# A change to a kernel

A Trainium2 kernel in raw Bass. Each change is traced through the code before it is run; then its result is given, and at the end why.

## The inputs

From the reference program:

~~~python
D_MODEL = 1024
BATCH = 1
SEQ = 512
DEPTH = 2
GRID_W = 64
CTX_LEN = 256
N_HEADS_TOTAL = 16
HEAD_DIM = D_MODEL // N_HEADS_TOTAL
N_HEADS_A = 4
N_KV_A = 2
N_HEADS_B = 4
DIFF_DIM = HEAD_DIM // 2
N_HEADS_C = 4
N_KV_C = 2
N_HEADS_D = 4
MIX_WIDTH = (N_HEADS_A + N_HEADS_B + N_HEADS_C + N_HEADS_D) * HEAD_DIM
Q_BLOCK = 128
WINDOW = 128
NA_ROWS = 8
NA_COLS = 16
ROPE_BASE = 10000.0
N_EXPERTS = 16
D_EXPERT = 1024
CAPACITY_FACTOR = 2
EPS = 1e-6
NEG_INF = -1e30
PROJ_WIDTHS = (
    N_HEADS_A * HEAD_DIM, N_KV_A * HEAD_DIM, N_KV_A * HEAD_DIM,
    N_HEADS_B * HEAD_DIM, N_HEADS_B * HEAD_DIM, N_HEADS_B * HEAD_DIM,
    N_HEADS_C * HEAD_DIM, N_KV_C * HEAD_DIM, N_KV_C * HEAD_DIM,
    N_HEADS_D * HEAD_DIM, N_HEADS_D * HEAD_DIM, N_HEADS_D * HEAD_DIM,
)
PROJ_DIM = sum(PROJ_WIDTHS)
SPLIT_POINTS = tuple(int(s) for s in np.cumsum(PROJ_WIDTHS)[:-1])
kernel_name = 'hybrid_dit_parallel_heads_ec_moe'
_drawn_inputs = setup_inputs
def setup_inputs(seed: int = 0) -> dict:
    key = jax.random.key(seed)
    ks = jax.random.split(key, 26)
    f32 = jnp.float32
    nrm = lambda k, shape, s: jax.random.normal(k, shape, f32) * s
    return {
        'x': nrm(ks[0], (BATCH, SEQ, D_MODEL), 1.0),
        'c': nrm(ks[1], (BATCH, D_MODEL), 1.0),
        'ctx': nrm(ks[2], (BATCH, CTX_LEN, D_MODEL), 1.0),
        'c_ctx': nrm(ks[3], (D_MODEL,), 1.0),
        'w_ada': nrm(ks[4], (DEPTH, D_MODEL, 6 * D_MODEL), 0.5 * D_MODEL ** -0.5),
        'b_ada': nrm(ks[5], (DEPTH, 6 * D_MODEL), 0.02),
        'g_pre_mix': 1.0 + nrm(ks[6], (DEPTH, D_MODEL), 0.05),
        'g_post_mix': 1.0 + nrm(ks[7], (DEPTH, D_MODEL), 0.05),
        'g_pre_ffn': 1.0 + nrm(ks[8], (DEPTH, D_MODEL), 0.05),
        'g_post_ffn': 1.0 + nrm(ks[9], (DEPTH, D_MODEL), 0.05),
        'w_in': nrm(ks[10], (DEPTH, D_MODEL, PROJ_DIM), D_MODEL ** -0.5),
        'w_out': nrm(ks[11], (DEPTH, MIX_WIDTH, D_MODEL), MIX_WIDTH ** -0.5),
        'q_gain_a': 1.0 + nrm(ks[12], (DEPTH, HEAD_DIM), 0.05),
        'k_gain_a': 1.0 + nrm(ks[13], (DEPTH, HEAD_DIM), 0.05),
        'lam_q1': nrm(ks[14], (DEPTH, DIFF_DIM), 0.1),
        'lam_k1': nrm(ks[15], (DEPTH, DIFF_DIM), 0.1),
        'lam_q2': nrm(ks[16], (DEPTH, DIFF_DIM), 0.1),
        'lam_k2': nrm(ks[17], (DEPTH, DIFF_DIM), 0.1),
        'subln_gain_b': 1.0 + nrm(ks[18], (DEPTH, HEAD_DIM), 0.05),
        'sink_c': nrm(ks[19], (DEPTH, N_HEADS_C), 0.5),
        'rpb_d': nrm(ks[20], (DEPTH, N_HEADS_D, 2 * NA_ROWS - 1, 2 * NA_COLS - 1), 0.5),
        'w_router': nrm(ks[21], (DEPTH, D_MODEL, N_EXPERTS), D_MODEL ** -0.5),
        'w_gate': nrm(ks[22], (DEPTH, N_EXPERTS, D_MODEL, D_EXPERT), D_MODEL ** -0.5),
        'w_up': nrm(ks[23], (DEPTH, N_EXPERTS, D_MODEL, D_EXPERT), D_MODEL ** -0.5),
        'w_down': nrm(ks[24], (DEPTH, N_EXPERTS, D_EXPERT, D_MODEL), D_EXPERT ** -0.5),
    }
def setup_inputs(seed=0):
    import zlib
    import numpy as np
    out = dict(_drawn_inputs(seed))
    spreads = {}
    factors = {'q_gain_a': 4.196, 'k_gain_a': 5.514, 'sink_c': 8.0}
    for name, (base, spread) in spreads.items():
        noise = np.random.default_rng([zlib.crc32(name.encode()), seed]).standard_normal(out[name].shape)
        drawn = base * np.exp(spread * noise) if base else spread * noise
        out[name] = jnp.asarray(drawn.astype(out[name].dtype))
    for name, factor in factors.items():
        out[name] = (out[name] * factor).astype(out[name].dtype)
    return out
~~~

## The kernel

This version passes the check below. Parts that the changes do not touch are left out, as marked.

~~~python
from contextlib import ExitStack
import math
import numpy as np
# ... lines 4 to 9 stand in the diff
AX_X = mybir.AxisListType.X
P = 128
D = 1024
KC = D // P
SEQ, CTX = 512, 256
NT, NC = (SEQ + CTX) // P, CTX // P
DEPTH = 2
HD = 64
GRID_W = 64
PROJ = 2560
NE = 16
# ... lines 21 to 23 left out
SCALE = HD ** -0.5
SCALE_B = (HD // 2) ** -0.5
# ... lines 26 to 36 stand in the diff
    return 0.8 - 0.6 * math.exp(-0.3 * l)
def rope_table():
    t = np.arange(SEQ)
    parts = []
    for dim in (HD, HD // 2):
        n = dim // 4
        inv = (np.float32(10000.0) ** (-np.arange(n, dtype=np.float32) / np.float32(n))).astype(np.float32)
        rows = (t // GRID_W).astype(np.float32)
        cols = (t % GRID_W).astype(np.float32)
        ang = np.concatenate([rows[:, None] * inv, cols[:, None] * inv], axis=-1).astype(np.float32)
        cos, sin = np.cos(ang), np.sin(ang)
# ... lines 48 to 108 stand in the diff
        for t in range(NT):
            for g in range(5):
                reads = not (g == 2 and l == DEPTH - 1 and t < NC)
# ... lines 112 to 122 left out
RAW_READ, P_LAST, SINKS = _counts()
# ... lines 124 to 127 left out
def hybrid_dit(nc, I, out, xn_dram, y_dram, rp_dram):
    with ExitStack() as ctx:
        def sb(name, shape, dt=F32):
            return ctx.enter_context(nc.sbuf_tensor(name, shape, dt))
        def sem(name):
            return ctx.enter_context(nc.semaphore(name))
        X = sb("X", [P, NT, D])
        ident = sb("ident", [P, P])
# ... lines 136 to 152 left out
        nlam = sb("nlam", [P, DEPTH])
        halfneg = sb("halfneg", [P, 8])
# ... lines 155 to 163 stand in the diff
                                **{x: s for x, s in zip(names[1:], shape[1:])})
            return v
        ada_ring = [at(80 + 16 * s, [KC, 512]) for s in range(3)]
        ada_row = [at(128 + 2 * s, [512], parts=2) for s in range(4)]
# ... lines 168 to 184 stand in the diff
        OT = [at(140 + 4 * s, [KC, P]) for s in range(2)]
        junk = at(148, [D])
        upd = at(152, [D])
# ... lines 188 to 193 stand in the diff
        hs = at(142, [D], parts=96)
        hsT = at(146, [KC, 96])
        sg = at(149, [2, 512], parts=96)
# ... lines 197 to 216 left out
        def pb(b, n=1):
            return ps[:, b:b + n, :].rearrange("p b n -> p (b n)")
# ... lines 219 to 236 left out
        s_prj = sem("s_prj")
        s_raw = sem("s_raw")
# ... lines 239 to 247 stand in the diff
        s_rpl = sem("s_rpl")
        s_bias = sem("s_bias")
        s_wout = sem("s_wout")
        s_sc = sem("s_sc")
        s_mx = sem("s_mx")
        s_ex = sem("s_ex")
# ... lines 254 to 289 left out
        s_w = [sem(f"s_w{s}") for s in range(RING)]
# ... lines 291 to 303 left out
        s_z = sem("s_z")
# ... lines 305 to 310 left out
        s_vlam = sem("s_vlam")
        s_ach = sem("s_ach")
# ... lines 313 to 318 stand in the diff
            return 0 if l < DEPTH - 1 else NC
        N_CLEAR = sum(NT - first_tile(l) for l in range(DEPTH))
        @block.sync
        def _(sp):
            def small(dst, src):
                sp.dma_start(dst, src).then_inc(s_in, 16)
# ... lines 325 to 329 left out
            def ada_load(n):
                if n >= 4:
                    sp.wait_ge(s_adat, n - 3)
# ... lines 333 to 361 left out
            for l in range(DEPTH):
                for t in range(NT - first_tile(l)):
                    sp.dma_start(y_dram[l][P * t:P * t + P, :], zero).then_inc(s_z, 16)
            for l in range(DEPTH):
                rows = LAYER_ROWS[l]
                if l == 0:
                    sp.wait_ge(s_z, 16 * N_CLEAR)
                sp.wait_ge(s_rpz, l + 1)
                sp.dma_start(rp[:, 48:79], I["rpb_d"][l].rearrange("h r c -> (h r) c")).then_inc(s_rpi, 16)
                sp.wait_ge(s_rpi, 16 * (l + 1))
                sp.dma_start(rp_dram[l].rearrange("c (r j) -> r c j", j=P),
                             rp.unsqueeze(1).broadcast_to([60, GRID_W, P])).then_inc(s_rpw, 16)
                sp.wait_ge(s_rpw, 16 * (l + 1))
                sp.wait_ge(s_prj, 5 * NT * (l + 1))
                for up in range(2):
                    for h in range(4):
# ... lines 378 to 384 stand in the diff
                wd = I["w_down"][l].rearrange("e (c p) n -> e p c n", p=P)
                def load_unit(e, part, slot):
                    if part < 4:
                        src = (wg, wu)[part % 2][e, :, :, 512 * (part // 2):512 * (part // 2) + 512]
                        dst = unit[slot].rearrange("p (c n) -> p c n", n=512)
                    else:
                        src = wd[e, :, 4 * (part - 4):4 * (part - 4) + 4, :]
# ... lines 392 to 409 stand in the diff
                        sp.dma_start(win[:, :, 512 * g:512 * g + 512],
                                     I["w_in"][l + 1].rearrange("(c p) n -> p c n", p=P)[:, :, 512 * g:512 * g + 512]
                                     ).then_inc(s_win[g], 16)
                sp.wait_ge(s_sct, 16 * NE * (l + 1))
                for n in rows:
                    t = ROW_TILES[n][1] - first_tile(l)
                    if n >= 2:
                        sp.wait_ge(s_yu, n - 1)
                    sp.dma_start(yrow[n % 2], y_dram[l][P * t:P * t + P, :]).then_inc(s_yl[n % 2], 16)
            for j, n in enumerate(LAYER_ROWS[DEPTH - 1]):
                sp.wait_ge(s_yu, n + 1)
                sp.dma_start(out[0, P * j:P * j + P, :], X[:, NC + j, :]).then_inc(s_out, 16)
            sp.wait_ge(s_out, 16 * (NT - NC))
        @block.gpsimd
        def _(pool):
            chain = [0]
            def link(ins):
                chain[0] += 1
                ins.then_inc(s_pch, 1)
                pool.wait_ge(s_pch, chain[0])
# ... lines 430 to 449 left out
            def inverse_root(dst, src, width, n_el, wait, done, value):
                pool.wait_ge(wait, value)
                link(pool.tensor_scalar(dst, src, 1.0 / width, EPS, ALU.mult, ALU.add))
                pool.tensor_tensor(dst, dst, halfneg[:, 0:n_el], ALU.pow).then_inc(done, 1)
            for l in range(DEPTH):
# ... lines 455 to 459 left out
                for t in range(NT):
                    n = NT * l + t
                    inverse_root(st[:, 8:14], st[:, 2:8], HD, 6, s_hss, s_hrs, n + 1)
# ... lines 463 to 468 stand in the diff
                        pool.wait_ge(s_on, n + 1)
                        inverse_root(st[:, 20:24], st[:, 16:20], HD, 4, s_bss, s_brs, n + 2)
# ... lines 471 to 477 left out
                M = 96 if l < DEPTH - 1 else CAP_X
# ... lines 479 to 508 left out
        def _(pe):
# ... lines 510 to 538 left out
            def gate_rows():
# ... lines 540 to 544 left out
                mm.then_inc(s_gm, 1)
                gate_no[0] += 1
            for l in range(DEPTH):
                def turn_rows(n):
                    pe.wait_ge(s_xn, n + 1)
                    if n:
                        pe.wait_ge(s_ht, n)
# ... lines 552 to 565 stand in the diff
                for t in range(NT):
                    n = NT * l + t
                    pe.wait_ge(s_ht, n + 1)
                    for g in range(5):
                        G = 5 * n + g
                        lo, hi = KV_SPAN[g] if only_kv(t) else (0, 512)
                        if t == 0:
                            pe.wait_ge(s_win[g], 16 * (l + 1))
                        if G >= 2:
                            pe.wait_ge(s_raw, G - 1)
                        for c in range(KC):
# ... lines 577 to 608 stand in the diff
                        src = Pb[(k - 1) % 4] if v["mixer"] == "B" else Pb[k % 4]
                        for j in range(v["nk"] // P):
                            mm = pe.transpose(pb(4 + j // 4)[:, P * (j % 4):P * (j % 4) + P], src[:, P * j:P * j + P], ident[:])
                        mm.then_inc(s_tn, 1)
                    for v in step["pv"]:
                        m = v["m"]
                        pe.wait_ge(s_ta, m + 1)
                        pe.wait_ge(s_tb, v["wide"])
                        if m >= 2:
# ... lines 618 to 624 stand in the diff
                for _ in range(2):
                    gate_rows()
                    pe.wait_ge(s_gb, gate_no[0])
                def turn_out(n):
                    t = ROW_TILES[n][1]
                    pe.wait_ge(s_on, n + 1)
                    if n:
                        pe.wait_ge(s_oc, n)
# ... lines 633 to 639 stand in the diff
                        turn_out(n + 1)
                    pe.wait_ge(s_oc, n + 1)
                    if n >= 2:
# ... lines 643 to 649 stand in the diff
                    pe.wait_ge(s_fxn, n + 1)
                    if n >= 2:
                        pe.wait_ge(s_fh, n - 1)
                        pe.wait_ge(s_fv, n - 1)
                    for c in range(KC):
                        mm = pe.transpose(pb(2 * (n % 2) + c // 4)[:, P * (c % 4):P * (c % 4) + P],
                                          fxn[n % 2][:, P * c:P * c + P], ident[:])
                    mm.then_inc(s_ft, 1)
                def turn_aff(n):
# ... lines 659 to 661 left out
                    pe.transpose(pb(6 + n % 2)[0:NE, 0:P], lg[:, n % 2, :], ident[:]).then_inc(s_lt, 1)
# ... lines 663 to 679 left out
                M = 96 if l < DEPTH - 1 else CAP_X
                pe.wait_ge(s_top, l + 1)
                pe.transpose(pb(4)[0:M, 0:NE], vals[:, 0:M], ident[0:NE, 0:NE])
                pe.transpose(pb(5)[0:M, 0:NE], idxf[:, 0:M], ident[0:NE, 0:NE]).then_inc(s_tt, 1)
                pe.wait_ge(s_tc, 2 * (l + 1))
                def turn_xe(e):
                    E = NE * l + e
                    pe.wait_ge(s_g[e % 2], 16 * (E // 2 + 1))
                    for half in range(2):
# ... lines 689 to 691 left out
                        for c in range(4 * half, 4 * half + 4):
                            mm = pe.transpose(pb(6 + half)[:, P * (c % 4):P * (c % 4) + M], xe[e % 2][0:M, P * c:P * c + P],
                                              ident[0:M, 0:M])
# ... lines 695 to 702 stand in the diff
                    if E:
                        pe.wait_ge(s_hs, 2 * (E - 1) + half + 1)
                    for c in range(KC):
                        mm = pe.matmul(pb(2 * half + part)[0:M, :], xeT[e % 2][:, c, 0:M], w[:, c, :],
                                       start=(c == 0), stop=(c == KC - 1))
                    mm.then_inc(s_wf, 1)
# ... lines 709 to 746 left out
        def _(act):
# ... lines 748 to 758 left out
            for l in range(DEPTH):
# ... lines 760 to 779 left out
                for t in range(NT):
                    n = NT * l + t
                    only_kv = l == DEPTH - 1 and t < NC
                    for g in range(5):
                        G = 5 * n + g
                        act.wait_ge(s_prj, G + 1)
                        if RAW_READ[G - 2] if G >= 2 else 0:
                            act.wait_ge(s_rawf, RAW_READ[G - 2])
                        for what, col, width, dst in GROUPS[g]:
                            if only_kv and what[0] == "q":
                                continue
                            src = pb(2 + G % 2)[:, col:col + width]
                            if what == "v":
                                ins = act.activation(V[:, t, dst:dst + width], src, ACT.Copy)
                            else:
                                ins = act.activation(raw[G % 2][:, col:col + width], src, ACT.Copy)
                        ins.then_inc(s_raw, 1)
                        if g == 1 and t + 1 < NT:
# ... lines 798 to 812 stand in the diff
                            act.activation(skx[:, k % 8:k % 8 + 1], sink8[:, l, u["h"]:u["h"] + 1], ACT.Exp,
                                           bias=nmx[:, k % 8:k % 8 + 1], scale=SCALE).then_inc(s_sk, 1)
                    for v in step["turn"]:
# ... lines 816 to 820 left out
                        act.activation(PT[m % 2][:, 0:w], pb(4)[:, 0:w], ACT.Copy).then_inc(s_ta, 1)
# ... lines 822 to 859 left out
                M = 96 if l < DEPTH - 1 else CAP_X
# ... lines 861 to 901 left out
        def _(dve):
            chain = [0]
            def link(ins):
                chain[0] += 1
                ins.then_inc(s_vch, 1)
                dve.wait_ge(s_vch, chain[0])
# ... lines 908 to 929 left out
            ins.then_inc(s_mod, 1)
# ... lines 931 to 936 left out
            dve.tensor_reduce(lams[:].rearrange("p l j -> p (l j)"), lamp[:].rearrange("p l j d -> p (l j) d"), AX_X,
                              ALU.add).then_inc(s_vlam, 1)
            dve.wait_ge(s_ach, 2)
            for l in range(DEPTH):
# ... lines 941 to 947 stand in the diff
                if q:
                    dve.wait_ge(s_gm, q)
                for c in range(KC):
                    ins = dve.tensor_scalar(diag[:, c, :], ident[:], gate[:, l, s, k, c:c + 1], None, ALU.mult)
                ins.then_inc(s_gd, 1)
                gate_no[0] += 1
            for l in range(DEPTH):
                rows = LAYER_ROWS[l]
                def normalise(n):
                    t = n - NT * l
                    dve.wait_ge(s_rs, n + 1)
# ... lines 959 to 1013 stand in the diff
                        if not work:
                            continue
                        dve.wait_ge(s_raw, G + 1)
                        r = raw[G % 2]
                        if g == 0:
                            lo = 256 if only_kv else 0
                            heads = slice(lo // HD, 6)
# ... lines 1021 to 1026 left out
                            dve.tensor_reduce(st[:, 2 + heads.start:8], n3, AX_X, ALU.add).then_inc(s_hss, 1)
# ... lines 1028 to 1030 left out
                            for j, (a, b) in enumerate(((0, 256), (256, 384))):
                                if a >= lo:
                                    v3 = tmp[0][:, a:b].rearrange("p (h d) -> p h d", d=HD)
                                    link(dve.tensor_tensor(v3, v3, qkgain[:, l, j, :].unsqueeze(1).broadcast_to(
# ... lines 1035 to 1060 stand in the diff
                            if u["right"]:
                                e = u["nk"]
                                link(dve.tensor_tensor(S[:, e - P:e], S[:, e - P:e], bandR[:], ALU.add))
# ... lines 1064 to 1068 left out
                        link(dve.tensor_reduce(nm, S[:, 0:u["nk"]], AX_X, ALU.max, negate=True))
                        if u["mixer"] == "C":
                            dve.tensor_scalar(nm, nm, nsink8[:, l, u["h"]:u["h"] + 1], SCALE, ALU.min, ALU.mult).then_inc(s_mx, 1)
# ... lines 1072 to 1081 stand in the diff
                        link(dve.tensor_tensor(rx[:, b:b + 1], rx[:, b:b + 1], nlam[:, l:l + 1], ALU.mult))
                        p0, p1 = Pb[(k - 1) % 4][:, 0:prev["nk"]], Pb[k % 4][:, 0:prev["nk"]]
                        link(dve.tensor_scalar(p1, p1, rx[:, b:b + 1], None, ALU.mult))
                        dve.scalar_tensor_tensor(p0, p0, rx[:, a:a + 1], p1, ALU.mult, ALU.add).then_inc(s_cb, 1)
                    for v in step["turn"]:
                        if v["nk"] > 512:
# ... lines 1088 to 1091 left out
                            dve.tensor_copy(PT[m % 2][:, 512:v["nk"]], pb(5)[:, 0:v["nk"] - 512]).then_inc(s_tb, 1)
# ... lines 1093 to 1184 left out
                M = 96 if l < DEPTH - 1 else CAP_X
# ... lines 1186 to 1228 left out
        return nc.dram_tensor(name, shape, F32, kind="Internal").ap()
# ... lines 1230 to 1235 left out
~~~

## The check

Each version is built for the chip and then run in the instruction-level simulator with its race detector on. The run must end, and the outputs must be finite and agree with the reference within bounds. A version can fail by a data race, a semaphore race, a deadlock, NaN or inf, wrong values, a read of memory that it has not written, or a refusal by the build. The simulator fills memory that was never written with NaN and refuses most reads of bytes that still belong to an earlier tile.

## Change 1, to the kernel above

~~~diff
--- before.py
+++ after.py
@@ -4,6 +4,7 @@
 import concourse.bass as bass
 from concourse import mybir
 F32 = mybir.dt.float32
+F32R = mybir.dt.float32r
 U32 = mybir.dt.uint32
 ALU = mybir.AluOpType
 ACT = mybir.ActivationFunctionType
@@ -26,11 +27,11 @@
 INV_SCALE = 1.0 / SCALE
 KiB = 256
 GROUPS = [
-    [("qa", 0, 256, 0), ("ka", 256, 128, 1024), ("v", 384, 128, 0)],
-    [("qb", 0, 256, 256), ("kb", 256, 256, 1152)],
+    [("qa", 0, 256, 0), ("ka", 256, 128, 0), ("v", 384, 128, 0)],
+    [("qb", 0, 256, 256), ("kb", 256, 256, 128)],
     [("v", 0, 256, 128), ("qc", 256, 256, 512)],
-    [("kc", 0, 128, 1408), ("v", 128, 128, 384), ("qd", 256, 256, 768)],
-    [("kd", 0, 256, 1536), ("v", 256, 256, 512)],
+    [("kc", 0, 128, 384), ("v", 128, 128, 384), ("qd", 256, 256, 768)],
+    [("kd", 0, 256, 512), ("v", 256, 256, 512)],
 ]
 KV_SPAN = [(256, 512), (256, 512), (0, 256), (0, 256), (0, 512)]
 def lam_init(l):
@@ -48,61 +49,71 @@
         parts += [np.repeat(cos, 2, axis=1), np.stack([-sin, sin], axis=-1).reshape(SEQ, dim)]
     return np.concatenate(parts, axis=1).astype(np.float32)
 def attention_plan():
-    scores, values = [], []
+    entries, scores, values, steps = [], [], [], []
+    turned = 0
+    def turn(l, t, x):
+        nonlocal turned
+        entries.append(dict(turn=True, l=l, t=t, mixer="ABCD"[x], x=x, no=turned, slot=len(entries),
+                            before=len(scores)))
+        turned += 1
+        part.append(entries[-1])
     for l in range(DEPTH):
-        for t in range(0 if l < DEPTH - 1 else NC, NT):
+        part = []
+        tiles = range(0 if l < DEPTH - 1 else NC, NT)
+        order = [(t, x) for t in tiles for x in range(4)]
+        turn(l, *order[0])
+        for at, (t, x) in enumerate(order):
             i = t - NC
-            for mixer in "ABCD":
-                for h in range(4):
-                    for c in range(2 if mixer == "B" else 1):
-                        u = dict(l=l, t=t, i=i, mixer=mixer, h=h, c=c, k=len(scores))
-                        if i < 0:
-                            u["segs"], u["vt"] = [(0, 0, 256)], [0, 1]
-                        elif mixer == "C":
-                            first, n = max(i - 1, 0), 3 if 0 < i < NT - NC - 1 else 2
-                            u["segs"] = [(0, 0, 256), (256, CTX + P * first, 256)]
-                            if n == 3:
-                                u["segs"].append((512, CTX + P * (first + 2), P))
-                            u["vt"] = [0, 1] + [NC + first + j for j in range(n)]
-                            u["left"] = i > 0
-                            u["right"] = i < NT - NC - 1
-                        else:
-                            u["segs"], u["vt"] = [(0, 0, 512), (512, 512, 256)], list(range(NT))
-                        u["nk"] = len(u["vt"]) * P
-                        if mixer in "AC":
-                            u["half"], u["qp"] = h // 2, (0 if mixer == "A" else 4) + h % 2
-                            u["kp"] = 0 if mixer == "A" else 3
-                            u["vcol"] = (0 if mixer == "A" else 384) + HD * (h // 2)
-                        else:
-                            u["half"], u["qp"] = h % 2, (2 if mixer == "B" else 6) + h // 2
-                            u["kp"] = (1 if mixer == "B" else 4) + h // 2
-                            u["vcol"] = (128 if mixer == "B" else 512) + HD * h
-                        u["ocol"] = 256 * "ABCD".index(mixer) + HD * h
-                        scores.append(u)
-                        if mixer != "B" or c == 1:
-                            u["m"] = len(values)
-                            values.append(u)
+            mixer, no = "ABCD"[x], turned - 1
+            for h in range(4):
+                for c in range(2 if mixer == "B" else 1):
+                    u = dict(turn=False, l=l, t=t, i=i, mixer=mixer, h=h, c=c, k=len(scores), slot=len(entries),
+                             q=no)
+                    if i < 0:
+                        u["segs"], u["vt"] = [(0, 0, 256)], [0, 1]
+                    elif mixer == "C":
+                        first, n = max(i - 1, 0), 3 if 0 < i < NT - NC - 1 else 2
+                        u["segs"] = [(0, 0, 256), (256, CTX + P * first, 256)]
+                        if n == 3:
+                            u["segs"].append((512, CTX + P * (first + 2), P))
+                        u["vt"] = [0, 1] + [NC + first + j for j in range(n)]
+                        u["left"] = i > 0
+                        u["right"] = i < NT - NC - 1
+                    else:
+                        u["segs"], u["vt"] = [(0, 0, 512), (512, 512, 256)], list(range(NT))
+                    u["nk"] = len(u["vt"]) * P
+                    u["kv"] = (0, 2, 6, 8)[x] + (h // 2 if mixer in "AC" else h)
+                    u["ocol"] = 256 * x + HD * h
+                    scores.append(u)
+                    entries.append(u)
+                    part.append(u)
+                    if mixer != "B" or c == 1:
+                        u["m"] = len(values)
+                        values.append(u)
+                    if (h, c) == (1, 0) and at + 1 < len(order):
+                        turn(l, *order[at + 1])
+        steps.append(part)
     wide = diffs = 0
     for v in values:
         wide += v["nk"] > 512
         v["wide"] = wide
         diffs += v["mixer"] == "B"
         v["diffs"] = diffs
-    steps = []
-    for l in range(DEPTH):
-        mine = [u for u in scores if u["l"] == l]
-        part = [dict(score=u, turn=[], pv=[]) for u in mine] + [dict(score=None, turn=[], pv=[]) for _ in range(4)]
+    out = []
+    for l, part in enumerate(steps):
+        rows = [dict(entry=u, turn=[], pv=[]) for u in part] + [dict(entry=None, turn=[], pv=[]) for _ in range(4)]
+        base = part[0]["slot"]
         for v in values:
             if v["l"] == l:
                 lag = 3 if v["mixer"] == "B" else 2
-                part[v["k"] - mine[0]["k"] + lag]["turn"].append(v)
-                part[v["k"] - mine[0]["k"] + lag + 1]["pv"].append(v)
-        steps.append(part)
-    return scores, values, steps
-SCORES, VALUES, STEPS = attention_plan()
-for _part in STEPS:
-    for _no, _step in enumerate(_part):
-        _step["no"] = _no
+                rows[v["slot"] - base + lag]["turn"].append(v)
+                rows[v["slot"] - base + lag + 1]["pv"].append(v)
+        for no, row in enumerate(rows):
+            row["no"] = no
+        out.append(rows)
+    return entries, scores, values, out
+ENTRIES, SCORES, VALUES, STEPS = attention_plan()
+TURNS = [e for e in ENTRIES if e["turn"]]
 def _counts():
     raw_read, done = [], 0
     for l in range(DEPTH):
@@ -155,9 +166,13 @@
         st = sb("st", [P, 64])
         wr = sb("wr", [P, KC, NE])
         arena = sb("arena", [P, 170 * KiB])
-        def at(kib, shape, dt=None, parts=P):
+        base = nc.lookup_mloc(arena).addr
+        def at(kib, shape, parts=P, rounded=None):
             n = int(np.prod(shape))
-            v = arena[0:parts, int(kib * KiB):int(kib * KiB) + n]
+            if rounded:
+                v = nc.alloc_sbuf_tensor_at(rounded, [P, n], F32R, offset=base + int(kib * 1024))[0:parts, 0:n]
+            else:
+                v = arena[0:parts, int(kib * KiB):int(kib * KiB) + n]
             if len(shape) > 1:
                 names = "abcd"[:len(shape)]
                 v = v.rearrange(f"p ({' '.join(names)}) -> p {' '.join(names)}",
@@ -168,17 +183,22 @@
         crow, crow2 = at(0, [D], parts=2), at(4, [D], parts=2)
         grow = at(8, [D], parts=8)
         win = at(0, [KC, PROJ])
-        qT = at(80, [8, NT * P])
-        kT = at(104, [6, NT * P])
+        Qrows = at(80, [NT, D])
+        Krows = at(104, [NT, 768])
         V = at(122, [NT, 768])
         xn = at(140, [D])
         hT = [at(144 + 4 * s, [KC, P]) for s in range(2)]
         raw = [at(152 + 2 * s, [512]) for s in range(2)]
         tmp = [at(156 + 2 * s, [512]) for s in range(3)]
-        qk = at(162, [1792])
         rpbT = at(0, [4, 14, GRID_W])
-        wout = at(16, [KC, D])
-        Ost = at(48, [NT, D])
+        Kst = at(14, [12, NT * P], rounded="Kst")
+        Qst = [at(50 + 4 * s, [2, 4, P], rounded=f"Qst{s}") for s in range(2)]
+        Qd_r = [at(58 + 4 * s, [2, 512], rounded=f"Qd{s}") for s in range(2)]
+        Qd = [v.bitcast(F32) for v in Qd_r]
+        Kd_r = [at(66 + 6 * s, [12, P], rounded=f"Kd{s}") for s in range(2)]
+        Kd = [v.bitcast(F32) for v in Kd_r]
+        wout = [at(x, [D]) for x in (104, 108, 112, 116, 66, 70, 74, 0)]
+        Ost = Qrows
         Pb = [at(140 + 3 * s, [768]) for s in range(4)]
         PT = [at(152 + 3 * s, [768]) for s in range(2)]
         rp = at(169.5, [P], parts=60)
@@ -188,6 +208,7 @@
         diag = at(156, [KC, P])
         GB = at(160, [2, D])
         RING = 8
+        SLOT = (1, 2, 3, 0, 4, 5, 6, 7)
         unit = [at(16 * s, [4096]) for s in range(RING)]
         xe = [at(128 + 4 * s, [D], parts=96) for s in range(2)]
         xeT = [at(136 + 3 * s, [KC, 96]) for s in range(2)]
@@ -239,9 +260,11 @@
         s_rawf = sem("s_rawf")
         s_hss = sem("s_hss")
         s_hrs = sem("s_hrs")
-        s_qk = sem("s_qk")
-        s_qkt = sem("s_qkt")
-        s_qkc = sem("s_qkc")
+        s_kd = sem("s_kd")
+        s_kt = sem("s_kt")
+        s_kc = sem("s_kc")
+        s_qh = sem("s_qh")
+        s_ql = sem("s_ql")
         s_rpi = sem("s_rpi")
         s_rpz = sem("s_rpz")
         s_rpw = sem("s_rpw")
@@ -313,6 +336,11 @@
         s_pch = sem("s_pch")
         block = ctx.enter_context(nc.Block())
         n_small = [0]
+        def paired(q, mixer):
+            d = HD // 2 if mixer == "B" else HD
+            q = q.rearrange("p (h d) -> p h d", d=d)
+            return (q.unsqueeze(2).broadcast_to([P, 256 // d, 2, d]),
+                    lambda v: v.rearrange("p (h r d) -> p h r d", r=2, d=d))
         def kind(t):
             return 0 if t < NC else 1
         def first_tile(l):
@@ -378,7 +406,9 @@
                         src = bass.AP(rp_dram.tensor, l * GRID_W * 60 * P + 63 + P * (15 * h + 1 - up),
                                       [[60 * P - 1, GRID_W], [P, 14], [1, GRID_W]])
                         sp.dma_start(rpbT[64 * up:64 * up + 64, h], src).then_inc(s_rpl, 16)
-                sp.dma_start(wout, I["w_out"][l].rearrange("(c p) n -> p c n", p=P)).then_inc(s_wout, 16)
+                sp.wait_ge(s_kc, NT * (l + 1))
+                for c in range(7):
+                    sp.dma_start(wout[c], I["w_out"][l][P * c:P * c + P, :]).then_inc(s_wout, 16)
                 sp.dma_start(wr[:], I["w_router"][l].rearrange("(c p) n -> p c n", p=P)).then_inc(s_wr, 16)
                 wg = I["w_gate"][l].rearrange("e (c p) f -> e p c f", p=P)
                 wu = I["w_up"][l].rearrange("e (c p) f -> e p c f", p=P)
@@ -392,18 +422,19 @@
                         dst = unit[slot].rearrange("p (c n) -> p c n", n=D)
                     sp.dma_start(dst, src).then_inc(s_w[slot], 16)
                 sp.wait_ge(s_pv, LAYER_VALUES[l][-1] + 1)
-                for n in range(4):
-                    load_unit(0, n, (n + 5) % RING)
+                sp.dma_start(wout[7], I["w_out"][l][7 * P:D, :]).then_inc(s_wout, 16)
+                for n in range(3):
+                    load_unit(0, n, SLOT[n % RING])
                 sp.wait_ge(s_om, rows[-1] + 1)
-                for n in range(4, 8):
-                    load_unit(n // 6, n % 6, (n + 5) % RING)
+                for n in range(3, 8):
+                    load_unit(n // 6, n % 6, SLOT[n % RING])
                 for n in rows:
                     t = ROW_TILES[n][1] - first_tile(l)
                     sp.wait_ge(s_fxn, n + 1)
                     sp.dma_start(xn_dram[l][P * t:P * t + P, :], fxn[n % 2]).then_inc(s_fst[n % 2], 16)
                 for n in range(8, 96):
                     sp.wait_ge(s_wf, 96 * l + n - 7)
-                    load_unit(n // 6, n % 6, (n + 5) % RING)
+                    load_unit(n // 6, n % 6, SLOT[n % RING])
                 if l + 1 < DEPTH:
                     sp.wait_ge(s_wf, 96 * (l + 1))
                     for g in range(5):
@@ -463,6 +494,13 @@
                     if t + 1 < NT:
                         pool.wait_ge(s_xn, n + 1)
                         inverse_root(st[:, 1:2], st[:, 0:1], D, 1, s_ss, s_rs, n + 2)
+                for e in TURNS:
+                    if e["l"] != l:
+                        continue
+                    pool.wait_ge(s_qh, e["no"] + 1)
+                    q, dup = paired(Qrows[:, e["t"], 256 * e["x"]:256 * e["x"] + 256], e["mixer"])
+                    pool.tensor_tensor(dup(Qd_r[e["no"] % 2][:, 1]), q, dup(Qd[e["no"] % 2][:, 0]), ALU.subtract
+                                       ).then_inc(s_ql, 1)
                 inverse_root(st[:, 20:24], st[:, 16:20], HD, 4, s_bss, s_brs, rows[0] + 1)
                 for n in rows:
                     if n < rows[-1]:
@@ -552,14 +590,6 @@
                     for c in range(KC):
                         mm = pe.transpose(pb(c // 4)[:, P * (c % 4):P * (c % 4) + P], xn[:, P * c:P * c + P], ident[:])
                     mm.then_inc(s_xt, 1)
-                def turn_qk(n, only_kv):
-                    pe.wait_ge(s_qk, n + 1)
-                    if n:
-                        pe.wait_ge(s_qkc, n)
-                    for b in range(8 if only_kv else 0, 14):
-                        o = b if b < 8 else b
-                        mm = pe.transpose(pb(4 + o // 4)[:, P * (o % 4):P * (o % 4) + P], qk[:, P * b:P * b + P], ident[:])
-                    mm.then_inc(s_qkt, 1)
                 def only_kv(t):
                     return l == DEPTH - 1 and t < NC
                 turn_rows(NT * l)
@@ -577,32 +607,43 @@
                             mm = pe.matmul(pb(2 + G % 2)[:, lo:hi], hT[n % 2][:, c, :],
                                            win[:, c, 512 * g + lo:512 * g + hi], start=(c == 0), stop=(c == KC - 1))
                         mm.then_inc(s_prj, 1)
-                        if g == 0 and t:
-                            turn_qk(n - 1, only_kv(t - 1))
                         if g == 2 and t + 1 < NT:
                             turn_rows(n + 1)
-                turn_qk(NT * l + NT - 1, False)
-                pe.wait_ge(s_qkc, NT * (l + 1))
-                pe.wait_ge(s_raw, 5 * NT * (l + 1))
+                for t in range(NT):
+                    n = NT * l + t
+                    pe.wait_ge(s_kd, n + 1)
+                    if n >= 2:
+                        pe.wait_ge(s_kc, n - 1)
+                    for b in range(12):
+                        mm = pe.transpose(pb(4 * (n % 2) + b // 4)[:, P * (b % 4):P * (b % 4) + P], Kd[n % 2][:, b, :], ident[:])
+                    mm.then_inc(s_kt, 1)
+                pe.wait_ge(s_kc, NT * (l + 1))
                 for step in STEPS[l]:
-                    u = step["score"]
+                    u = step["entry"]
                     if u:
-                        k = u["k"]
-                        if k >= 2:
-                            pe.wait_ge(s_ex, k - 1)
-                        r0 = HD * u["half"] + (32 * u["c"] if u["mixer"] == "B" else 0)
-                        r1 = r0 + (32 if u["mixer"] == "B" else HD)
+                        S = pb(2 * (u["slot"] % 2), 2)
+                        if u["slot"] >= 2:
+                            pe.wait_ge(s_ex, u["slot"] - 1)
+                    if u and u["turn"]:
+                        pe.wait_ge(s_ql, u["no"] + 1)
+                        for b in range(8):
+                            mm = pe.transpose(S[:, P * b:P * b + P], Qd[u["no"] % 2][:, b // 4, P * (b % 4):P * (b % 4) + P],
+                                              ident[:])
+                        mm.then_inc(s_sc, 1)
+                    elif u:
+                        r0, r1 = (HD * u["c"], HD * u["c"] + HD) if u["mixer"] == "B" else (0, P)
+                        pe.wait_ge(s_ex, TURNS[u["q"]]["slot"] + 1)
                         for col, src, width in u["segs"]:
-                            mm = pe.matmul(pb(2 * (k % 2), 2)[:, col:col + width],
-                                           qT[r0:r1, u["qp"], P * u["t"]:P * u["t"] + P],
-                                           kT[r0:r1, u["kp"], src:src + width], start=True, stop=True)
+                            for part in range(2):
+                                mm = pe.matmul(S[:, col:col + width], Qst[u["q"] % 2][r0:r1, part, u["h"], :],
+                                               Kst[r0:r1, u["kv"], src:src + width], start=(part == 0), stop=(part == 1))
                         mm.then_inc(s_sc, 1)
                     for v in step["turn"]:
                         m, k = v["m"], v["k"]
                         if v["mixer"] == "B":
                             pe.wait_ge(s_cb, v["diffs"])
                         else:
-                            pe.wait_ge(s_ex, k + 1)
+                            pe.wait_ge(s_ex, v["slot"] + 1)
                         if m:
                             pe.wait_ge(s_ta, m)
                             pe.wait_ge(s_tb, v["wide"] - (v["nk"] > 512))
@@ -618,7 +659,7 @@
                             pe.wait_ge(s_o, m - 1)
                         for j, vt in enumerate(v["vt"]):
                             mm = pe.matmul(pb(6 + m % 2)[:, 0:HD], PT[m % 2][:, P * j:P * j + P],
-                                           V[:, vt, v["vcol"]:v["vcol"] + HD], start=(j == 0), stop=(j == len(v["vt"]) - 1))
+                                           V[:, vt, HD * v["kv"]:HD * v["kv"] + HD], start=(j == 0), stop=(j == len(v["vt"]) - 1))
                         mm.then_inc(s_pv, 1)
                 rows = LAYER_ROWS[l]
                 pe.wait_ge(s_o, LAYER_VALUES[l][-1] + 1)
@@ -633,7 +674,7 @@
                     for c in range(KC):
                         mm = pe.transpose(pb(c // 4)[:, P * (c % 4):P * (c % 4) + P], Ost[:, t, P * c:P * c + P], ident[:])
                     mm.then_inc(s_ot, 1)
-                pe.wait_ge(s_wout, 16 * (l + 1))
+                pe.wait_ge(s_wout, 16 * KC * (l + 1))
                 turn_out(rows[0])
                 for n in rows:
                     if n < rows[-1]:
@@ -643,7 +684,7 @@
                         pe.wait_ge(s_xu, n - 1)
                     for h in range(2):
                         for c in range(KC):
-                            mm = pe.matmul(pb(2 + 2 * (n % 2) + h), OT[n % 2][:, c, :], wout[:, c, 512 * h:512 * h + 512],
+                            mm = pe.matmul(pb(2 + 2 * (n % 2) + h), OT[n % 2][:, c, :], wout[c][:, 512 * h:512 * h + 512],
                                            start=(c == 0), stop=(c == KC - 1))
                     mm.then_inc(s_om, 1)
                 def turn_f(n):
@@ -695,8 +736,8 @@
                         mm.then_inc(s_et, 1)
                 def weights(e, part):
                     n = 6 * e + part
-                    pe.wait_ge(s_w[(n + 5) % RING], 16 * (12 * l + n // RING + 1))
-                    return unit[(n + 5) % RING]
+                    pe.wait_ge(s_w[SLOT[n % RING]], 16 * (12 * l + n // RING + 1))
+                    return unit[SLOT[n % RING]]
                 def gate_up(e, half, part):
                     w = weights(e, 2 * half + part).rearrange("p (c n) -> p c n", n=512)
                     E = NE * l + e
@@ -798,15 +839,36 @@
                             square_rows(n + 1)
                         if g == 2 and t + 1 < NT:
                             modulate(n + 1)
+                def high_parts(no):
+                    e = TURNS[no]
+                    q, dup = paired(Qrows[:, e["t"], 256 * e["x"]:256 * e["x"] + 256], e["mixer"])
+                    if no >= 2:
+                        act.wait_ge(s_sc, TURNS[no - 2]["slot"] + 1)
+                    act.activation(dup(Qd_r[no % 2][:, 0]), q, ACT.Copy).then_inc(s_qh, 1)
+                first = [e["no"] for e in TURNS if e["l"] == l]
+                act.wait_ge(s_rawf, RAW_READ[5 * NT * (l + 1) - 1])
+                high_parts(first[0])
+                high_parts(first[1])
+                for t in range(NT):
+                    n = NT * l + t
+                    act.wait_ge(s_kt, n + 1)
+                    act.activation(Kst[:, :, P * t:P * t + P], pb(4 * (n % 2), 3).rearrange("p (b n) -> p b n", n=P),
+                                   ACT.Copy).then_inc(s_kc, 1)
                 for step in STEPS[l]:
-                    u = step["score"]
-                    if u:
+                    u = step["entry"]
+                    if u and u["turn"]:
+                        act.wait_ge(s_sc, u["slot"] + 1)
+                        act.activation(Qst[u["no"] % 2].rearrange("p s h n -> p (s h n)"), pb(2 * (u["slot"] % 2), 2),
+                                       ACT.Copy).then_inc(s_ex, 1)
+                        if u["no"] + 2 <= first[-1]:
+                            high_parts(u["no"] + 2)
+                    elif u:
                         k = u["k"]
                         act.wait_ge(s_mx, k + 1)
                         last = P_LAST[k]
                         if last:
                             act.wait_ge(s_tn, last)
-                        act.activation(Pb[k % 4][:, 0:u["nk"]], pb(2 * (k % 2), 2)[:, 0:u["nk"]], ACT.Exp,
+                        act.activation(Pb[k % 4][:, 0:u["nk"]], pb(2 * (u["slot"] % 2), 2)[:, 0:u["nk"]], ACT.Exp,
                                        bias=nmx[:, k % 8:k % 8 + 1], scale=SCALE_B if u["mixer"] == "B" else SCALE,
                                        accum_out=sumx[:, k % 8:k % 8 + 1]).then_inc(s_ex, 1)
                         if u["mixer"] == "C":
@@ -941,7 +1003,6 @@
                 link(dve.tensor_tensor(nlam[:, l:l + 1], lams[:, l, 1:2], lams[:, l, 0:1], ALU.subtract))
                 link(dve.tensor_scalar(nlam[:, l:l + 1], nlam[:, l:l + 1], lam_init(l), None, ALU.subtract))
             dve.wait_ge(s_const, 2)
-            dve.wait_ge(s_z, 16 * N_CLEAR)
             gate_no = [0]
             def gate_rows(l, s, k):
                 q = gate_no[0]
@@ -959,55 +1020,33 @@
                     if n:
                         dve.wait_ge(s_xt, n)
                     dve.tensor_scalar(xn, X[:, t, :], st[:, 1:2], None, ALU.mult).then_inc(s_xn, 1)
-                def rotate(dst, src, t, heads, dim):
-                    if t < NC:
-                        link(dve.tensor_copy(dst, src))
-                        return
+                def rotate(src, t, heads, dim):
                     off = 0 if dim == HD else 128
                     table = rope[:, t - NC, off:off + 2 * dim]
                     cos = table[:, 0:dim].unsqueeze(1).broadcast_to([P, heads, dim])
                     sin = table[:, dim:2 * dim].rearrange("p (j e) -> p e j", e=2)
-                    w = heads * dim
-                    a = tmp[1][:, 0:w].rearrange("p (h d) -> p h d", d=dim)
-                    b = tmp[2][:, 0:w].rearrange("p (h d) -> p h d", d=dim)
-                    s3 = src if len(src.shape) == 3 else src.rearrange("p (h d) -> p h d", d=dim)
+                    a = tmp[1][:, 0:heads * dim].rearrange("p (h d) -> p h d", d=dim)
+                    b = tmp[2][:, 0:heads * dim].rearrange("p (h j e) -> p e h j", e=2, j=dim // 2)
+                    s3 = src.rearrange("p (h d) -> p h d", d=dim)
+                    s4 = src.rearrange("p (h j e) -> p e h j", e=2, j=dim // 2)
                     dve.tensor_tensor(a, s3, cos, ALU.mult)
                     for e in range(2):
-                        o = b.rearrange("p h (j e) -> p e h j", e=2)[:, e]
-                        i = s3.rearrange("p h (j e) -> p e h j", e=2)[:, 1 - e]
-                        ins = dve.tensor_tensor(o, i, sin[:, e].unsqueeze(1).broadcast_to([P, heads, dim // 2]), ALU.mult)
+                        ins = dve.tensor_tensor(b[:, e], s4[:, 1 - e],
+                                                sin[:, e].unsqueeze(1).broadcast_to([P, heads, dim // 2]), ALU.mult)
                     link(ins)
-                    return a, b
-                def place(what, col, width, dst, n, t, src):
+                def place(what, width, dst, t, src):
                     dim = HD // 2 if what[1] == "b" else HD
-                    out = qk[:, dst:dst + width]
-                    swap = what in ("qa", "qc")
-                    def order(v):
-                        return v.rearrange("p (a b d) -> p a b d", a=2, b=2)
-                    if swap:
-                        out = out.rearrange("p (b a d) -> p a b d", b=2, a=2)
+                    out = (Qrows if what[0] == "q" else Krows)[:, t, dst:dst + width]
                     if what[1] == "d" or t < NC:
-                        return dve.tensor_copy(out, order(src) if swap else src)
-                    rotate(None, src, t, width // dim, dim)
-                    a, b = tmp[1][:, 0:width], tmp[2][:, 0:width]
-                    if swap:
-                        a, b = order(a), order(b)
-                    return dve.tensor_tensor(out, a, b, ALU.add)
-                def store_qk(n, only_kv):
-                    t = n - NT * l
-                    dve.wait_ge(s_qkt, n + 1)
-                    if not only_kv:
-                        dve.tensor_copy(qT[:, :, P * t:P * t + P], pb(4, 2).rearrange("p (b n) -> p b n", n=P))
-                    dve.tensor_copy(kT[:, :, P * t:P * t + P], pb(6, 2)[:, 0:768].rearrange("p (b n) -> p b n", n=P)
-                                    ).then_inc(s_qkc, 1)
+                        return dve.tensor_copy(out, src)
+                    rotate(src, t, width // dim, dim)
+                    return dve.tensor_tensor(out, tmp[1][:, 0:width], tmp[2][:, 0:width], ALU.add)
                 normalise(NT * l)
                 for t in range(NT):
                     n = NT * l + t
                     only_kv = l == DEPTH - 1 and t < NC
                     for g in range(5):
                         G = 5 * n + g
-                        if g == 0 and t:
-                            store_qk(n - 1, l == DEPTH - 1 and t - 1 < NC)
                         if g == 2 and t + 1 < NT:
                             normalise(n + 1)
                         work = [x for x in GROUPS[g] if x[0] != "v" and not (only_kv and x[0][0] == "q")]
@@ -1035,26 +1074,37 @@
                                         [P, (b - a) // HD, HD]), ALU.mult))
                             r = tmp[0]
                         for j, (what, col, width, dst) in enumerate(work):
-                            ins = place(what, col, width, dst, n, t, r[:, col:col + width])
+                            ins = place(what, width, dst, t, r[:, col:col + width])
                             if j < len(work) - 1:
                                 link(ins)
-                        if g < 4:
-                            ins.then_inc(s_rawf, 1)
-                            dve.wait_ge(s_rawf, RAW_READ[G])
-                        else:
+                        ins.then_inc(s_rawf, 1)
+                        dve.wait_ge(s_rawf, RAW_READ[G])
+                for t in range(NT):
+                    n = NT * l + t
+                    if n >= 2:
+                        dve.wait_ge(s_kt, n - 1)
+                    spans = [(b0, b1, d) for b0, b1, d in ((0, 2, HD), (2, 6, HD // 2), (6, 12, HD))]
+                    for part in range(2):
+                        for b0, b1, d in spans:
+                            src = Krows[:, t, HD * b0:HD * b1].rearrange("p (h d) -> p h d", d=d)
+                            hi, lo = (v[n % 2][:, b0:b1, :].rearrange("p b n -> p (b n)")
+                                      .rearrange("p (h s d) -> p s h d", s=2, d=d) for v in (Kd, Kd_r))
+                            if part == 0:
+                                ins = dve.tensor_copy(lo[:, 0], src)
+                            else:
+                                ins = dve.tensor_tensor(lo[:, 1], src, hi[:, 0], ALU.subtract)
+                        if part == 0:
                             link(ins)
-                            dve.tensor_copy(st[:, 40:41], st[:, 8:9]).then_inc(s_rawf, 1)
-                            dve.tensor_copy(st[:, 41:42], st[:, 8:9]).then_inc(s_qk, 1)
-                store_qk(NT * l + NT - 1, False)
+                    ins.then_inc(s_kd, 1)
                 dve.wait_ge(s_rpl, 16 * 8 * (l + 1))
                 bias = rpbT.rearrange("p h s c -> p (h s) c")
                 mask = colmask[:].unsqueeze(1).broadcast_to([P, 56, GRID_W])
                 link(dve.scalar_tensor_tensor(bias, bias, INV_SCALE, mask, ALU.mult, ALU.add))
                 for step in STEPS[l]:
-                    u = step["score"]
-                    if u:
-                        k, S = u["k"], pb(2 * (u["k"] % 2), 2)
-                        dve.wait_ge(s_sc, k + 1)
+                    u = step["entry"]
+                    if u and not u["turn"]:
+                        k, S = u["k"], pb(2 * (u["slot"] % 2), 2)
+                        dve.wait_ge(s_sc, u["slot"] + 1)
                         if u["mixer"] == "C" and u["i"] >= 0:
                             if u["left"]:
                                 link(dve.tensor_tensor(S[:, 256:384], S[:, 256:384], bandL[:], ALU.add))
@@ -1072,10 +1122,10 @@
                         else:
                             dve.tensor_scalar(nm, nm, SCALE_B if u["mixer"] == "B" else SCALE, None, ALU.mult).then_inc(s_mx, 1)
                     j = step["no"]
-                    prev = STEPS[l][j - 1]["score"] if j else None
-                    if prev and prev["mixer"] == "B" and prev["c"] == 1:
+                    prev = STEPS[l][j - 1]["entry"] if j else None
+                    if prev and not prev["turn"] and prev["mixer"] == "B" and prev["c"] == 1:
                         k = prev["k"]
-                        dve.wait_ge(s_ex, k + 1)
+                        dve.wait_ge(s_ex, prev["slot"] + 1)
                         a, b = (k - 1) % 8, k % 8
                         dve.reciprocal(rx[:, a:a + 1], sumx[:, a:a + 1])
                         link(dve.reciprocal(rx[:, b:b + 1], sumx[:, b:b + 1]))
~~~

### Trace

1. Hunks in order.
 - `F32R` is added. `GROUPS` gets new K destinations 0, 128, 384, 512.
 - `attention_plan`: `entries` holds turns and scores under a common `slot`; fields `q`, `kv`.
 - `at(...)` gains `rounded` views. New `Qrows`, `Krows`, `Kst`, `Qst`, `Qd`, `Kd`, eight `wout` pieces; `Ost = Qrows`; `qk`, `qT`, `kT` go. `SLOT` replaces `(n + 5) % RING`.
 - Semaphores: `s_qk`, `s_qkt`, `s_qkc` out; `s_kd`, `s_kt`, `s_kc`, `s_qh`, `s_ql` in. Helper `paired`.
 - SP: `wout` in eight DMAs, new unit order. Pool: Q low parts. PE: K turns, Q turns, two-part scores. ACT: `high_parts`, K and Q copies. DVE: `s_z` wait removed, `place` into rows, K split.

2. Space, in KiB. win 0-80, Qrows 80-104, Krows 6*768*4 = 18: 104-122, V 122-140. In attention: rpbT 0-14, Kst 12*768*4 = 36: 14-50, Qst 50-58, Qd 58-66, Kd 66-78. wout: 104-120, 66-78, 0-4. These are disjoint where live together, except deliberate aliases: wout over Krows/Kd/rpbT, Ost over Qrows, and win under the attention buffers.

3. Can a win reader survive until Kd, Qd or Kst is written? DVE reaches Kd only after `dve.wait_ge(s_raw, G + 1)` for G = 29, which follows `s_prj` 30. ACT waits `s_rawf` at `RAW_READ[5 * NT * (l + 1) - 1]` before `high_parts`; group 4 always has `kd` work, so that count covers G = 29. Kst follows `s_kt`, behind all projections in PE order, and the Trainium skill's TensorE page says matmuls start and complete in program order. No win reader is left.

4. `s_rawf`: every group with work now increments once, group 4 included. The skipped group (2, context, last layer) matches `reads = not (...)`. Groups 0 to 4 of t=0 give 1..5 in layer 0, so totals agree. The DVE wait on the same value drains tmp and rows before the next group.

5. K turns. t=0: DVE rounds three spans into `lo[:, 0]`, links, subtracts with `hi[:, 0]` read through the F32 view, increments `s_kd` to 1. Widths: 128 columns give 2 heads (d=64) in blocks 0-1; 256 give 8 half-heads (d=32) in 2-5; 384 give 6 heads in 6-11. n=2 reuses Kd[0] after `s_kt` 1. Layer 1, n=6, asks 5 and has it.

6. K turn PSUM: n=0 uses banks 4-6, n=1 banks 0-2. Does ACT still read bank 2 or banks 0-1? `s_kd` comes after DVE saw all `s_raw`, hence ACT's last projection read; the xn turns in 0-1 were consumed before the matmuls. n=2 waits `s_kc` 1, n=5 waits 4, the last reuse being n-2. Scores begin after `pe.wait_ge(s_kc, NT * (l + 1))`. This also covers the removed `s_raw` and `s_qkc` waits.

7. Plan. Slots: turn 0 at 0, scores h0, h1 at 1, 2, turn 1 at 3, then h2, h3 at 4, 5; B then begins at slot 6 with q=1. `no = turned - 1` gives q = 0, 1, ..., and layer 1 starts at 24 with its own `turn(l, *order[0])`. The last pair adds no turn.

8. Score banks: slot s uses banks 2*(s%2), two of them, after `s_ex` s-1, so slot s-2 is copied or exponentiated. Both `s_ex` and `s_sc` get one increment per entry, turn or score, in order. DVE waits `s_sc` slot+1 and skips turns. Slot 0 waits for no `s_ex`, but `s_kc` freed its banks; slot 1 uses 2-3, freed likewise.

9. Qst[no%2]: the readers of turn no-2 are issued on PE before turn no's transposes, and ACT copies after their `s_sc`. Qd[no%2]: `high_parts(no)` waits `s_sc` of turn no-2, which followed Pool's read through `s_ql`. Calls are first[0], first[1], then no+2 until first[-1]: each turn once, 24 in layer 0 and 16 in layer 1. Turn 2 at PE needs `s_ql` 3, from `s_qh` 3, issued by ACT after turn 0: no cycle. Pool's loop ends before its subln root; that root serves the output phase, though the `s_bss` producer lines are left out.

10. Values: Kst rows hold [hi, lo]; Qst part 0 is [hi, hi], part 1 [lo, lo]. Their sum is the full product. B rows 64c to 64c+64 hold [hi32, lo32] of component c, matching `paired` with d=32. `kv` 0, 2, 6, 8 plus head matches Krows blocks and V offsets 0, 128, 384, 512. Layer 1 never reads unwritten context Q: tiles start at NC.

11. Accumulation: for C, segments (0,256) and (256,256) share a bank. Does the second `start` spoil the first? The inner loop over `part` closes each segment first; the PSUM page says only bits are cleared, not data. The 512-wide segment fits one bank.

12. Operands: both score operands are F32R, written rounded by ACT; transposes see F32 views with F32 `ident`. Pool reads and writes only SBUF. No shape mismatch shows. Whether `offset=base + ...` is in bytes is the builder's; 1024 per KiB agrees with bytes.

13. P slots: lag is now in slots, so a turned P comes no later in scores than before. B k at `slot + 3` needs `s_cb`, done by DVE at slot+1, where `prev` is the c=1 entry even when a turn sits between c=0 and c=1. `P_LAST` lines are left out.

14. wout: pieces 0-6 follow `s_kc` 6(l+1), after DVE's reads of Krows and PE's of Kd. Piece 7 over rpbT follows the last `s_pv`, so the last D bias is used. PE waits 128(l+1), the full sum. Units 0-2 in slots 1, 2, 3 (16-64) overlap only Kst, Qst, Qd, dead by then; the end at 64 misses wout at 66. Units 3-7 (slots 0, 4-7) follow `s_om`, when Ost and wout are read out. `SLOT` is a permutation with period 8, so counts 12*l + n//8 + 1 hold.

15. Ost over Qrows: block (t,x) is overwritten after its PV, which follows its scores, its turn, `s_ql` and `s_qh`; both Qrows readers are past. In layer 0 Qrows overlaps `ada_ring`, read on PE ahead of the projections; in layer 1 it overlaps slots 5-6, whose reads precede `s_wf` 96 and the new win.

16. The removed `dve.wait_ge(s_z, 16 * N_CLEAR)`: does DVE now write over `zero` while DMAs read it? The definition of `zero` is left out. The one removed DVE buffer, `qk` at 162-169, would explain the wait; no printed write before attention touches 162-169. GB at 160-168 comes after attention, which needs `s_rpl`, behind `sp.wait_ge(s_z, 16 * N_CLEAR)`. The y_dram clears are ordered before the unit loads by that same SP wait. This remains open only by the unseen address.

17. Forecast: no fault follows from the printed lines. The riskiest new access is ACT's write of Qd and Kst over win, closed by the `s_rawf` wait and `s_kt`; the residual doubt is the address of `zero` and the builder's handling of the rounded views. A pass is expected.

Verdict before the run: it passes the check (chance of passing: 77 in 100).

### Result

The version passed the check.

## Why change 1 passed

A near version read memory that it had not written, or went out of bounds:

~~~text
RuntimeError: Attempt to read data for sbuf tensor arena (id: 29) accessed memory that's potentially conflicting with
  - Kd0_54 (line 173, 
~~~

From that version to this one:

~~~diff
--- before.py
+++ after.py
@@ -65,9 +65,9 @@
         for at, (t, x) in enumerate(order):
             i = t - NC
-            mixer = "ABCD"[x]
+            mixer, no = "ABCD"[x], turned - 1
             for h in range(4):
                 for c in range(2 if mixer == "B" else 1):
                     u = dict(turn=False, l=l, t=t, i=i, mixer=mixer, h=h, c=c, k=len(scores), slot=len(entries),
-                             q=turned - 1)
+                             q=no)
                     if i < 0:
                         u["segs"], u["vt"] = [(0, 0, 256)], [0, 1]
@@ -194,6 +194,8 @@
         Kst = at(14, [12, NT * P], rounded="Kst")
         Qst = [at(50 + 4 * s, [2, 4, P], rounded=f"Qst{s}") for s in range(2)]
-        Qd, Qd_r = ([at(58 + 4 * s, [2, 512], rounded=r and f"Qd{s}") for s in range(2)] for r in (False, True))
-        Kd, Kd_r = ([at(66 + 6 * s, [12, P], rounded=r and f"Kd{s}") for s in range(2)] for r in (False, True))
+        Qd_r = [at(58 + 4 * s, [2, 512], rounded=f"Qd{s}") for s in range(2)]
+        Qd = [v.bitcast(F32) for v in Qd_r]
+        Kd_r = [at(66 + 6 * s, [12, P], rounded=f"Kd{s}") for s in range(2)]
+        Kd = [v.bitcast(F32) for v in Kd_r]
         wout = [at(x, [D]) for x in (104, 108, 112, 116, 66, 70, 74, 0)]
         Ost = Qrows
~~~

The easiest place to break was how the rounded bytes are read. `Kd_r` and `Qd_r` come from `nc.alloc_sbuf_tensor_at(...)`, tensors of their own laid over `arena`. Their bytes are written under those names and then read as F32: by DVE in `ins = dve.tensor_tensor(lo[:, 1], src, hi[:, 0], ALU.subtract)`, by Pool through `dup(Qd[e["no"] % 2][:, 0])`, and by PE in both transposes.

The lines that keep it right are `Kd = [v.bitcast(F32) for v in Kd_r]` and its `Qd` twin: the F32 view stays a view of the tensor that wrote the bytes.

In the near version, `rounded=r and f"Kd{s}"` with `r` False took the `arena[...]` branch of `at`. `Kd` was then an `arena` slice over bytes written as `Kd0`. The message fits this: a read "for sbuf tensor arena" of memory "potentially conflicting" with `Kd0_54`. The diff's first hunk mends a separate fault that the message does not report: `q=turned - 1`, evaluated inside the head loop, gave the heads created after `turn(l, *order[at + 1])` the number of the next turn, so their scores would have used the next mixer's queries. The reader is not named; likely it is the DVE subtraction, the first read of `Kd[0]`.

The rule comes from the check and the message: the simulator refuses most reads of bytes that belong to another tensor. `Kst` and `Qst` are read under their own names. The `wout` pieces over `Kd` are written by DMA under `arena` before PE reads them.

The trace in hindsight. The forecast was right, but no step asked under which tensor the `Kd` and `Qd` bytes are read. Step 5 ("read through the F32 view") and step 12 ("transposes see F32 views") passed the place without naming the bitcast.

Step 6 is false: "n=0 uses banks 4-6, n=1 banks 0-2". With `pb(4 * (n % 2) + b // 4)`, n=0 uses banks 0-2 and n=1 uses banks 4-6. Its `s_raw` and `s_kc` reasons still close the place. Step 16's "The one removed DVE buffer, `qk`" is not right either: DVE also wrote the removed `qT` and `kT`, though their ranges, 80-122, are still written by DVE as `Qrows` and `Krows`.

The result settles, for the simulator, step 12's doubt over the offset and rounded views and step 16's over the removed `s_z` wait. Steps 9, 13, 15 and 16 leaned on left-out lines: the `s_bss` producer, `P_LAST`, the `ada_ring` readers and the address of `zero`.

To carry over. When a change lays a second tensor over an arena to give bytes another dtype, check that each read goes through the tensor that last wrote those bytes, or a bitcast of it, not through an arena slice at the same address.
